# A change to a kernel

A Trainium2 kernel in raw Bass. Each change is traced through the code before it is run; then its result is given, and at the end why.

## The inputs

From the reference program:

~~~python
D_MODEL = 2048
BATCH = 1
SEQ = 256
DEPTH = 1
ATT_HEADS = 16
ATT_KV_HEADS = 2
HEAD_DIM = 64
ATT_WIDTH = ATT_HEADS * HEAD_DIM
KV_WIDTH = ATT_KV_HEADS * HEAD_DIM
GROUP = ATT_HEADS // ATT_KV_HEADS
WINDOW = 128
BLOCK = 128
ROT_DIM = HEAD_DIM // 4
ROPE_THETA = 500000.0
HG_HEADS = 8
HG_EXPAND = 128
HG_HEAD_V = 128
HG_F_WIDTH = HG_HEADS * HG_EXPAND
HG_V_WIDTH = HG_HEADS * HG_HEAD_V
CHUNK = 64
N_LB = DEPTH + 1
FFN_HIDDEN = ((8 * D_MODEL // 3 + 255) // 256) * 256
N_MOD = 6
IN_COLS = ATT_WIDTH + 2 * KV_WIDTH + 2 * HG_F_WIDTH + 2 * HG_V_WIDTH + 2 * D_MODEL
EPS = 1e-6
PLE_DIM = 256
ATT_HEAD_DIM = 64
ATT_WIDTH_2 = D_MODEL // 2
ATT_HEADS_2 = ATT_WIDTH_2 // ATT_HEAD_DIM
BAND_CHUNKS = 9
MAX_REL_DIST = 256
GLA_HEADS = 4
GLA_WIDTH = D_MODEL // 2
GLA_DV = GLA_WIDTH // GLA_HEADS
GLA_KEY_WIDTH = GLA_WIDTH // 2
GLA_DK = GLA_KEY_WIDTH // GLA_HEADS
GLA_GATE_RANK = 16
GLA_GATE_TAU = 16.0
MIX_WIDTH = ATT_WIDTH_2 + GLA_WIDTH
D_FF = 5632
CONV_WIDTH = 3
def setup_inputs(seed=0):
    out = dict(first_inputs(seed))
    for name, value in second_inputs(seed + 1).items():
        if name != "x":
            out[name + "_2"] = value
    return out
def setup_inputs(seed=0):
    import zlib
    import numpy as np
    out = dict(_drawn_inputs(seed))
    spreads = {}
    factors = {'attn_sinks': 2.68,
     'hg_lower_bounds': 3.502,
     'gla_norm_w_2': 3.563,
     'b_ffn_conv_2': 4.668,
     'norm_ple_w_2': 27.221,
     'att_rel_bias_2': 3.854}
    for name, (base, spread) in spreads.items():
        noise = np.random.default_rng([zlib.crc32(name.encode()), seed]).standard_normal(out[name].shape)
        drawn = base * np.exp(spread * noise) if base else spread * noise
        out[name] = __import__('jax').numpy.asarray(drawn.astype(out[name].dtype))
    for name, factor in factors.items():
        out[name] = (out[name] * factor).astype(out[name].dtype)
    return out
~~~

## The kernel

This version passes the check below. Parts that the changes do not touch are left out, as marked.

~~~python
from contextlib import ExitStack, contextmanager
import numpy as np
import concourse.bass as bass
from concourse import mybir
from concourse.alu_op_type import AluOpType as ALU
ACT = mybir.ActivationFunctionType
AX_X = mybir.AxisListType.X
F32 = mybir.dt.float32
F32R = mybir.dt.float32r
I32 = mybir.dt.int32
P = 128
TOK = 256
# ... lines 13 to 133 left out
        after = self.split_turn
# ... lines 135 to 138 left out
        return (self.split0 + i * self.split_turn + at, at % 4, after - at,
                2 * (self.n0 + i * self.turn + j) + h, b, h, full, self.units[j][3])
    def vector_items(self, i, idx):
        if idx >= len(self.halves):
            i, idx = i + 1, idx - len(self.halves)
        at = next(n for n, x in enumerate(self.items) if x[1:] == ("half", idx))
        found = []
        while True:
            number, kind, n = self.items[at]
            after = self.items[at + 1][0] if at + 1 < len(self.items) else 2 * self.turn
            found.append((kind, i, n, number, after - number))
            at += 1
            if at == len(self.items) or self.items[at][1] == "half":
                return found
    def mod_done(self, i, n):
        number = next(x[0] for x in self.items if x[1:] == ("mod", 4 * n + 3))
        return 8 + 2 * (self.n0 + i * self.turn) + number + 1
    def mod_sum(self, i, n):
        return self.mod_base // 4 + i * len(self.sums) + n
    def unit_number(self, i, j):
        return self.n0 + i * self.turn + j
    def done(self, i, g):
        g_, j, h, _ = self.halves[self.end[g] - 1]
        return 4 + self.split0 + i * self.split_turn + self.split_at[j] + h + 1
    def free(self, i, g):
        p = self.pair[g]
        return 1 + self.q0[p] + i * self.qper[p] + self.use[g]
    def freed(self, i, g):
        return self.free(i, g) + 1
class Plan:
    def __init__(self):
        self.n, self.split, self.fill, self.q, self.mod_units = 0, 0, [0] * 4, [0, 0], 0
        full = (KD, COLS)
        half = (ATT_W // P, COLS)
        self.first = Phase(self, 1, [full, full, (KD, 2 * KV_W), full], quarters=True)
        self.mix_in = Phase(self, 1, [None] * 4 + [full] * 7
                            + [full, half] * (2 * D // COLS) + [full] * (D // COLS),
                            mod=[0] * 4 + [2, 2, 2, 1, 1, 2, 2] + [0] * 4 + [2, 1] * 3
                            + [3, 1] * 3 + [4, 4, 4, 3])
        self.up1, self.down1 = [], []
        for _, n in FFN_PARTS:
            self.up1.append(Phase(self, n, [full, full]))
            self.down1.append(Phase(self, 2, [(4 * n, COLS), (4 * n, COLS)], mod=[0, 4]))
        self.mix_in2 = Phase(self, 1, [full] * 8 + [None] + [full] * 4
                             + [half] * (D // COLS))
        self.mix_out2 = Phase(self, D // COLS // 2, [half, half], pair0=1)
        self.proj = [Phase(self, 1, [(2 * PLE // P, COLS // 2)] * 2, pair0=1, tight=True)]
        self.up2, self.down2 = [], []
        for _, n in FFN_PARTS:
            self.up2.append(Phase(self, n, [full, full]))
            self.down2.append(Phase(self, 2, [(4 * n, COLS), (4 * n, COLS)]))
        self.proj.append(Phase(self, 1, [(2 * PLE // P, COLS // 2)] * 2, tight=True))
        self.ple = Phase(self, 1, [full] * (D // COLS))
ALL_BANKS = (1, 1, 1, 1)
SIDE = {
    (5, 0): [("rope", ALL_BANKS)],
    (5, 1): [("rope4", (1, 0, 0, 0))],
    (5, 2): [("attn0_s0", ALL_BANKS)],
    (6, 0): [("mod_in0", (0, 0, 0, 1))],
    (6, 1): [("attn0_t0", ALL_BANKS)],
    (6, 2): [("attn0_s1", ALL_BANKS)],
    (7, 0): [("attn0_v0", (1, 0, 0, 0))],
    (7, 1): [("attn0_t1", ALL_BANKS)],
    (7, 2): [("attn0_s2", ALL_BANKS)],
    (8, 0): [("attn0_v1", (1, 0, 0, 0))],
    (8, 1): [("attn0_t2", ALL_BANKS)],
    (8, 2): [("attn0_s3", ALL_BANKS)],
    (9, 0): [("attn0_v2", (1, 0, 0, 0)), ("mod_in1", (0, 0, 0, 1))],
    (9, 1): [("attn0_t3", ALL_BANKS)],
    (10, 0): [("attn0_v3", (1, 0, 0, 0))],
    (10, 1): [("att0", ALL_BANKS)],
    (10, 2): [("diag0", ALL_BANKS)],
    (11, 0): [("level0", ALL_BANKS)],
    (11, 1): [("mod_in2", (0, 0, 0, 1))],
    (11, 2): [("level1", ALL_BANKS)],
    (12, 1): [("level2", ALL_BANKS)],
    (13, 1): [("level3", ALL_BANKS)],
    (13, 2): [("level4", ALL_BANKS)],
    (15, 0): [("level5", ALL_BANKS)],
    (16, 1): [("rec0_k", ALL_BANKS)],
# ... lines 219 to 226 stand in the diff
    (25, 2): [("mod_in7", (0, 0, 0, 1))],
    (26, 0): [("merged_a", ALL_BANKS)],
    (26, 1): [("merged_b", (1, 1, 0, 0))],
    (27, 0): [("merged_c", (1, 1, 0, 0))],
    (27, 2): [("mod_in8", (0, 0, 0, 1))],
    (28, 1): [("mod_in9", (0, 0, 0, 1))],
    (29, 1): [("mod_in10", (0, 0, 0, 1))],
    (30, 1): [("mod_in11", (0, 0, 0, 1))],
}
LEVEL_EXP = {(10, 2): 0, (11, 0): 1, (11, 2): 2, (12, 1): 3, (13, 0): 4, (14, 0): 5}
LEVEL_FACTORS = {(10, 2): 0, (11, 1): 1, (12, 0): 2, (13, 0): 3, (13, 1): 4, (14, 1): 5}
LEVEL_GRAM = {(11, 0): 0, (11, 2): 1, (12, 1): 2, (13, 1): 3, (13, 2): 4, (15, 0): 5}
# ... lines 239 to 245 stand in the diff
    (2, 1): [("conv", ALL_BANKS)],
    (4, 0): [("low_rank", (0, 1, 0, 0))],
    (4, 2): [("attn1_s0", ALL_BANKS)],
    (5, 1): [("attn1_t0", ALL_BANKS)],
    (5, 2): [("attn1_s1", ALL_BANKS)],
    (6, 0): [("attn1_v0", (1, 0, 0, 0))],
    (6, 1): [("attn1_t1", ALL_BANKS)],
    (6, 2): [("attn1_s2", ALL_BANKS)],
    (7, 0): [("attn1_v1", (1, 0, 0, 0))],
    (7, 1): [("attn1_t2", ALL_BANKS)],
    (7, 2): [("attn1_s3", ALL_BANKS)],
    (9, 0): [("attn1_v2", (1, 0, 0, 0))],
    (9, 1): [("attn1_t3", ALL_BANKS)],
    (9, 2): [("gate", (1, 1, 0, 0))],
    (10, 0): [("attn1_v3", (1, 0, 0, 0))],
    (10, 1): [("att1", ALL_BANKS)],
    (11, 2): [("gla", (1, 1, 0, 0)), ("rec1_k", (0, 0, 1, 1))],
    (12, 1): [("ple", (1, 0, 0, 0))],
    (13, 0): [("rec1_u0", (1, 1, 0, 0)), ("rec1_u1", (0, 0, 1, 1))],
    (13, 1): [("rec1_u2", (1, 1, 0, 0))],
    (14, 0): [("rec1_o", ALL_BANKS)],
    (15, 1): [("heads1", ALL_BANKS)],
}
SCORES_2 = {(4, 2): 0, (5, 2): 1, (6, 2): 2, (7, 2): 3}
TURN_2 = {(5, 1): 0, (6, 1): 1, (7, 1): 2, (9, 1): 3}
VALUES_2 = {(6, 0): 0, (7, 0): 1, (9, 0): 2, (10, 0): 3}
def parts(phase, g):
    n = phase.end[g] - (phase.end[g - 1] if g else 0)
    return {8: [(0, 3), (3, 6), (6, 8)], 4: [(0, 2), (2, 4)], 0: []}[n]
def bank_uses(plan):
    uses = [("c", (1, 0, 0, 0)), ("norm0", (2, 2, 2, 2)), ("cols", (1, 0, 0, 0)), ("bias", (1, 0, 0, 0)),
            ("ada", (4, 0, 0, 0)), ("first_kv", (0, 1, 0, 0)), ("first_qh", (0, 0, 1, 1))]
    for at in sorted(SIDE):
        uses += SIDE[at]
    uses += [
        ("norm1", (2, 2, 2, 2)), ("up1_0", (FFN_PARTS[0][1],) * 4), ("mod_down0", (0, 0, 0, 2)),
        ("up1_1", (FFN_PARTS[1][1],) * 4), ("mod_down1", (0, 0, 0, 2)),
        ("norm2", (2, 2, 2, 2))]
    for at in sorted(SIDE_2):
        uses += SIDE_2[at]
    return uses + [
        ("norm3", (2, 2, 2, 2)), ("up2_0", (FFN_PARTS[0][1],) * 4),
        ("up2_1", (FFN_PARTS[1][1],) * 4),
        ("norm4", (2, 2, 2, 2))]
UNCOUNTED = ("first_kv", "first_qh", "up1_0", "up1_1", "up2_0", "up2_1")
def bank_bases(plan):
    at, full, base, full_base = [0] * 4, [0] * 4, {}, {}
    for name, uses in bank_uses(plan):
        base[name], full_base[name] = tuple(at), tuple(full)
        at = [a + u for a, u in zip(at, uses)]
        if name not in UNCOUNTED:
            full = [a + u for a, u in zip(full, uses)]
    return base, full_base
@contextmanager
def turns(eng, n, first=0):
    if n == first + 1:
        yield first
    else:
        with eng.Fori(first, n) as i:
            yield i
def build_program(nc, a, out):
    plan = Plan()
    bank0, bank_full0 = bank_bases(plan)
    with ExitStack() as ctx:
        def sb(name, shape, dt=F32):
            return ctx.enter_context(nc.sbuf_tensor(name, shape, dt))
        sems = {}
        def sem(name):
            if name not in sems:
                sems[name] = ctx.enter_context(nc.semaphore(name))
            return sems[name]
        X0 = -(-nc.sbuf_base // 32) * 32
        x = sb("x", [P, TT, D])
        tokbuf = sb("tokbuf", [P, TT, D])
        h_both = sb("h_both", [P, 2, KD, TOK], F32R)
        h_hi, h_lo = h_both[:, 0, :, :], h_both[:, 1, :, :]
        raw = sb("raw", [P, 4, KU, COLS])
        w_hi = sb("w_hi", [P, 4, 2, COLS], F32R)
        w_lo = sb("w_lo", [P, 4, 2, COLS], F32R)
        GATE0 = -(-nc.sbuf_base // 32) * 32
# ... lines 326 to 449 left out
        bank_full = [sem(f"bank_full{n}") for n in range(4)]
# ... lines 451 to 466 left out
        def filled(name, b, k=0):
            return bank_full0[name][b] + k + 1
# ... lines 469 to 478 left out
        def mod_bias_uses(ph, i, n):
            first, per = [0, 0], [0, 0]
            for other, *_ in MODS:
                now = [0, 0]
                for m in range(len(other.sums)):
                    now[mod_buffer(other, m)] += 1
                if other is ph:
                    per = now
                    break
                first = [f + other.iters * x for f, x in zip(first, now)]
            b = mod_buffer(ph, n)
            before = sum(mod_buffer(ph, m) == b for m in range(n))
            return first[b] + i * per[b] + before + 1
        def load_mod(sp, ph, i, j, q):
            n = q // 4
            place_ = mod_place(ph, n)
            g = mod_column(ph, i, n)
            if q % 4 == 0:
                s_ = ph.mod_sum(i, n) + 1 - ph.buffers
                if ph.iters > 1 or s_ > 0:
                    sp.wait_ge(sem("mod_summed"), s_)
                if ph.iters > 1:
                    sp.sem_inc(sem("slot_seen"), 1)
                b = mod_buffer(ph, n)
                sp.wait_ge(sem("mod_b_zero"), place_ + 1)
                sp.dma_start(mod_b[place_][0:1, b, :], a["b_ada"][:, bass.ds(g * COLS, COLS)]
                             ).then_inc(mod_b_full[b], 16)
            sp.wait_ge(split_lo, 2 * ph.unit_number(i, j) + 2)
            if ph.iters > 1:
                sp.sem_inc(sem("slot_seen"), 1)
            sp.dma_start(raw[:, j % 4], cut(w_ada, (q % 4) * KU, KU, g * COLS, COLS)
                         ).then_inc(raw_full[j % 4], 16)
        def add_mod(dve, ph, i, q, number, inc):
            n = q // 4
            place_ = mod_place(ph, n)
            j = number // 2
            acc = mod_acc[place_][:, mod_buffer(ph, n), :]
            done = 3 * (ph.mod_base + i * ph.mod_units + q)
            dve.wait_ge(raw_full[j % 4], 16 * (ph.fill0[j % 4] + i * ph.per[j % 4] + ph.occ[j] + 1))
            if q % 4 == 0:
                s_ = ph.mod_sum(i, n) + 1 - ph.buffers
                if ph.iters > 1 or s_ > 0:
                    dve.wait_ge(sem("mod_summed"), s_)
                dve.wait_ge(mod_b_full[mod_buffer(ph, n)], 16 * mod_bias_uses(ph, i, n))
            else:
                before = next(x[0] for x in ph.items if x[1:] == ("mod", q - 1))
                dve.wait_ge(split_lo, 8 + 2 * (ph.n0 + i * ph.turn) + before + 1)
            for k in range(KU):
                cc = cols[:, ROW["c"] + (q % 4) * KU + k:ROW["c"] + (q % 4) * KU + k + 1]
                if k:
                    dve.wait_ge(sem("mod_order"), done + k)
                start = mod_b[place_][:, mod_buffer(ph, n), :] if q % 4 == 0 and k == 0 else acc
                ins = nc.vector.scalar_tensor_tensor(acc, raw[:, j % 4, k, :], cc, start,
                                                     ALU.mult, ALU.add)
                if k < KU - 1:
                    ins.then_inc(sem("mod_order"), 1)
                else:
                    ins.then_inc(split_lo, inc)
        def sum_pe(pe, acc, o, as_rows):
            if as_rows:
                return pe.matmul(o, ones[:], acc, start=True, stop=True, skip_group_check=True)
            for f in range(4):
                part = slice(f * P, (f + 1) * P)
                mm = pe.matmul(o[:, f:f + 1], acc[:, part], ones[:, 0:1], start=(f == 0), stop=(f == 3),
                               skip_group_check=True)
            return mm
        def mod_bank(ph, i, n):
            name = mod_of(ph)
            if name == "mod_in":
                return f"mod_in{n}", 0
            return name, i * len(ph.sums) + n
        def mod_pe(pe, ph, i, g, only=None):
            for n, due in enumerate(ph.sums):
                if (due != g) if only is None else n != only:
                    continue
                place_ = mod_place(ph, n)
                b = mod_buffer(ph, n)
                stage, k = mod_bank(ph, i, n)
                pe.wait_ge(split_lo, ph.mod_done(i, n))
                pe.wait_ge(bank_free[3], fill(stage, 3, k))
# ... lines 559 to 572 stand in the diff
                else:
                    dst = gate_row[:, bass.ds((c % 4 + i) * COLS, COLS)]
                    ins = nc.vector.tensor_tensor(dst, dst, bank[:, 3, :], ALU.mult)
                ins.then_inc(bank_free[3], 1)
        def load_phase(sp, ph, source):
            with turns(sp, ph.iters) as i:
                for j, (g, k0, nk, ncol) in enumerate(ph.units):
                    if g == "mod":
                        load_mod(sp, ph, i, j, k0)
                        continue
                    sp.wait_ge(split_lo, 2 * ph.unit_number(i, j) + 2)
                    if ph.iters > 1:
                        sp.sem_inc(sem("slot_seen"), 1)
                    b = ph.buffer(j)
                    sp.dma_start(raw[:, b, 0:nk, 0:ncol], source(i, g, k0, nk, ncol)
                                 ).then_inc(raw_full[b], 16)
        def split_w_hi(act, ph, i, first, last):
            for idx in range(first, last):
                m, slot, inc, _, rs, h, full, ncol = ph.half(i, idx)
                act.wait_ge(raw_full[rs], full)
                act.wait_ge(w_used, m + 1)
                nc.scalar.activation(w_hi[:, slot, :, 0:ncol], raw[:, rs, 2 * h:2 * h + 2, 0:ncol],
                                     ACT.Copy).then_inc(split_hi, inc)
        def split_w_lo(dve, ph, i, first, last):
            for idx in range(first, last):
                m, slot, _, _, rs, h, full, ncol = ph.half(i, idx)
                for kind, turn, n, number, inc in ph.vector_items(i, idx):
                    if kind == "mod":
                        add_mod(dve, ph, turn, n, number, inc)
                        continue
                    dve.wait_ge(split_hi, m + 1)
                    nc.vector.tensor_tensor(w_lo[:, slot, :, 0:ncol],
                                            raw[:, rs, 2 * h:2 * h + 2, 0:ncol],
                                            w_hi[:, slot, :, 0:ncol].bitcast(F32),
                                            ALU.subtract).then_inc(split_lo, inc)
        def span(ph, g, final=False, part=None):
            first = (ph.end[g - 1] if g else 0) + 4
            last = ph.end[g] + 4
            if part is not None:
                first, last = first + part[0], first + part[1]
            if final:
                first, last = min(first, len(ph.halves)), min(last, len(ph.halves))
            return first, last
        def products(pe, ph, i, g, hi, lo, k_first=0, transposed=False, ready=None,
                     hidden=None, part=None):
            ps = psum[ph.pair[g]]
            start, stop = (ph.end[g - 1] if g else 0), ph.end[g]
            part = part or (0, stop - start)
            if part[0] == 0:
                pe.wait_ge(psum_free[ph.pair[g]], ph.free(i, g))
            for idx in range(start + part[0], start + part[1]):
                _, slot, inc, m, _, _, _, ncol = ph.half(i, idx)
                pe.wait_ge(split_lo, 8 + m + 1)
                if hidden and hidden[2] == 0 and idx % 2 == 0:
                    pe.wait_ge(hidden[0], hidden[1] + ph.halves[idx][3] // 4)
                if ready:
                    tile_ready(pe, ready, (k_first + ph.halves[idx][3]) // 2)
                for kk in range(2):
                    k = k_first + ph.halves[idx][3] + kk
                    first = idx == start and kk == 0
                    last = idx == stop - 1 and kk == 1
                    wh, wl = w_hi[:, slot, kk, :], w_lo[:, slot, kk, :]
                    if not transposed:
                        for t in range(TT):
                            o = ps[:, t, 0:ncol]
                            xh, xl = hi[:, k, t * P:(t + 1) * P], lo[:, k, t * P:(t + 1) * P]
                            pe.matmul(o, xh, wh[:, 0:ncol], start=first, stop=False,
                                      skip_group_check=True)
                            pe.matmul(o, xh, wl[:, 0:ncol], start=False, stop=False,
                                      skip_group_check=True)
                            mm = pe.matmul(o, xl, wh[:, 0:ncol], start=False, stop=last,
                                           skip_group_check=True)
                    else:
                        for f in range(-(-ncol // P)):
                            n = min(P, ncol - f * P)
                            o = ps[0:n, f // 2, (f % 2) * TOK:(f % 2 + 1) * TOK]
                            fh, fl = wh[:, f * P:f * P + n], wl[:, f * P:f * P + n]
                            pe.matmul(o, fh, hi[:, k, :], start=first and f % 2 == 0, stop=False,
                                      skip_group_check=True)
                            pe.matmul(o, fh, lo[:, k, :], start=False, stop=False,
# ... lines 653 to 696 left out
        def ada_dve(dve, q, u):
# ... lines 698 to 700 left out
            if u == 0 and q >= 2:
                dve.wait_ge(bank_full[0], filled("ada", 0, q - 2))
# ... lines 703 to 715 left out
        def first_h_dve(dve, chain, q):
            dve.wait_ge(bank_full[0], filled("ada", 0, q))
# ... lines 718 to 769 left out
        def transpose_pe(pe, stage, src, tiles, r=None, first=0):
            for b in range(tiles // 2):
                transpose_pair_pe(pe, stage, src, b, r, first)
        def transpose_pair_pe(pe, stage, src, b, r=None, first=0):
# ... lines 774 to 784 left out
        def up_products(pe, ph, i, g, stage, ready=None, part=(0, 8)):
# ... lines 786 to 820 left out
        def normed_products(pe, ph, stage, r, transposed=False, up=None):
# ... lines 822 to 830 left out
        def split_act(act, stage, hi, tiles, gain=None, shift=None, between=None, ahead=4):
            for b in range(tiles // 2):
# ... lines 833 to 839 left out
                act.wait_ge(bank_full[b % 4], filled(stage, b % 4, b // 4))
# ... lines 841 to 852 left out
        def gained_pair_act(act, stage, b, gain):
            act.wait_ge(bank_full[b % 4], filled(stage, b % 4, b // 4))
# ... lines 855 to 866 left out
        def split_dve(dve, stage, hi, lo, tiles, gain=None, shift=None, between=None, ahead=4):
# ... lines 868 to 872 left out
            if shift is not None:
                for b in range(tiles // 2):
                    dve.wait_ge(bank_full[b % 4], filled(stage, b % 4, b // 4))
# ... lines 876 to 976 left out
        def softmax_dve(dve, chain, r, b, s, mask):
            if r == 1:
                dve.wait_ge(sem("toep_masked"), 1)
            for hh in range(4):
                h = 4 * b + hh
                dve.wait_ge(bank_full[hh], filled(f"attn{r}_s{b}", hh))
# ... lines 983 to 1015 left out
        def turn_act(act, r, b, p_):
            if b:
                act.wait_ge(bank_full[0], filled(f"attn{r}_v{b - 1}", 0))
            for hh in range(4):
                act.wait_ge(bank_full[hh], filled(f"attn{r}_t{b}", hh))
# ... lines 1021 to 1036 left out
        def values_dve(dve, chain, r, b):
# ... lines 1038 to 1042 left out
            dve.wait_ge(bank_full[0], filled(f"attn{r}_v{b}", 0))
# ... lines 1044 to 1101 left out
        def recurrence_keys_act(act, r):
            heads, dv, _, _, kt, _, _, _, sq = REC[r]
            for b in range(2 * heads // 4):
                o = KEY_BANK[r] + b
                act.wait_ge(bank_full[o], filled(f"rec{r}_k", o))
# ... lines 1107 to 1109 left out
        def recurrence_squares_act(act, r):
            for b in range(4):
                act.wait_ge(bank_full[b], filled(f"rec{r}_o", b))
            nc.scalar.activation(junk[:], bank[:].rearrange("p b c -> p (b c)"), ACT.Square
                                 ).then_inc(sem(f"rec{r}_sq"), 1)
        def recurrence_states_dve(dve, r, chunks):
            heads, dv, _, _, _, _, _, st, _ = REC[r]
            per_bank = COLS // dv
            for c in chunks:
                for n in range(2):
                    b = 2 * (c % 2) + n
                    dve.wait_ge(bank_full[b], filled(f"rec{r}_u{c}", b))
# ... lines 1122 to 1287 left out
        def _(act):
# ... lines 1289 to 1295 left out
            for b in range(KD // 2):
                act.wait_ge(bank_full[b % 4], filled("norm0", b % 4, b // 4))
# ... lines 1298 to 1338 left out
            for g in range(4, len(ph.groups)):
                for s, part in enumerate(parts(ph, g)):
# ... lines 1341 to 1387 left out
                    if at == (5, 0):
                        for b in range(4):
                            act.wait_ge(bank_full[b], filled("rope", b))
# ... lines 1391 to 1393 left out
                    if at == (5, 1):
                        act.wait_ge(bank_full[0], filled("rope4", 0))
# ... lines 1396 to 1407 left out
                    if at == (19, 0):
                        split_act(act, "heads0", rec_hi, HG_W // P)
# ... lines 1410 to 1413 left out
                    if at == (22, 0):
                        act.wait_ge(sem("mod_summed"), FIRST_PLACE)
# ... lines 1416 to 1468 left out
            for g in range(len(ph.groups)):
                for s, part in enumerate(parts(ph, g)):
# ... lines 1471 to 1489 left out
                    if at == (4, 1):
                        act.wait_ge(bank_full[1], filled("low_rank", 1))
                        nc.scalar.activation(gate_lr[:], bank[0:RANK, 1, 0:TOK], ACT.Copy).then_inc(bank_free[1], 1)
                    if g <= 12 and s == 2:
# ... lines 1494 to 1513 left out
                        else:
                            act.wait_ge(bank_full[3], filled("attn1_s3", 3))
                            nc.scalar.activation(vg[:, :, (g - 11) * COLS:(g - 10) * COLS], ps[:], ACT.Copy
                                                 ).then_inc(free, 1)
                    if at == (12, 0):
                        act.wait_ge(bank_full[1], filled("gate", 1))
# ... lines 1520 to 1654 left out
        def _(dve):
            chain = Chain(dve, "dve_order")
            dve.sem_inc(split_lo, 8)
            dve.sem_inc(psum_free[0], 1)
            dve.sem_inc(psum_free[1], 1)
            for b in range(4):
                dve.sem_inc(bank_free[b], 1)
            dve.sem_inc(sem("hid_product"), 1)
            dve.sem_inc(sem("conv_tap0"), 1)
            dve.sem_inc(sem("ada_used"), 4)
            dve.wait_ge(bank_full[0], filled("c", 0))
            nc.vector.tensor_copy(cols[:, 0:KD], bank[:, 0, 0:KD]).then_inc(bank_free[0], 1)
            dve.wait_ge(bank_free[0], emptied("c", 0))
            def late_columns_dve():
                dve.wait_ge(bank_full[0], filled("cols", 0))
                nc.vector.tensor_copy(cols[:, KD:N_ROWS], bank[:, 0, KD:N_ROWS]).then_inc(bank_free[0], 1)
                dve.wait_ge(bank_free[0], emptied("cols", 0))
                dve.wait_ge(bank_full[0], filled("bias", 0))
# ... lines 1673 to 1730 left out
            def pick(stage, sc, mask, nbanks):
                for b in range(nbanks):
                    dve.wait_ge(bank_full[b], filled(stage, b))
# ... lines 1734 to 1745 left out
            for g in range(4, len(ph.groups)):
                for s, part in enumerate(parts(ph, g)):
# ... lines 1748 to 1764 left out
                    if at in MOD_SUM:
                        mod_dve(dve, ph, 0, g, MOD_SUM[at])
# ... lines 1767 to 1812 left out
                    if at == (19, 0):
                        split_dve(dve, "heads0", rec_hi, rec_lo, HG_W // P)
# ... lines 1815 to 1843 left out
            dve.sem_inc(psum_free[pair], 1)
# ... lines 1845 to 1850 left out
            for part, (g0, n) in enumerate(FFN_PARTS):
                ph = plan.up1[part]
                def up1_dve(i, begun=0):
# ... lines 1854 to 1858 left out
                    for n_ in range(2):
                        dve.sem_inc(psum_free[n_], 1)
# ... lines 1861 to 1865 left out
                    for b in range(4):
                        dve.sem_inc(bank_free[b], 1)
# ... lines 1868 to 1916 left out
            for g in range(len(ph.groups)):
                for s, part in enumerate(parts(ph, g)):
# ... lines 1919 to 1929 left out
                    if at == (9, 2):
                        for f in range(GLA_H):
                            if f % 2 == 0:
                                dve.wait_ge(bank_full[f // 2], filled("gate", f // 2))
# ... lines 1934 to 1960 left out
                    if at == (2, 2):
                        for b in range(4):
                            dve.wait_ge(bank_full[b], filled("conv", b))
# ... lines 1964 to 2007 left out
            for part, (g0, n) in enumerate(FFN_PARTS):
                ph = plan.up2[part]
                def up2_dve(i, begun=0):
                    for g in range(2):
# ... lines 2012 to 2016 left out
                        if g == 0:
                            for n_ in range(2):
                                dve.sem_inc(psum_free[n_], 1)
                        else:
                            for b in range(4):
                                dve.sem_inc(bank_free[b], 1)
# ... lines 2023 to 2098 left out
        def _(pool):
            chain = Chain(pool, "pool_order")
            pool.sem_inc(sem("hid_lo"), 1)
            pool.sem_inc(sem("hid2_lo"), 1)
            pool.sem_inc(sem("hid_ready"), 1)
# ... lines 2104 to 2141 left out
            pool.sem_inc(sem("masks_ready"), 1)
# ... lines 2143 to 2185 left out
            for b in range(4):
                pool.wait_ge(bank_free[b], emptied("heads0", b))
# ... lines 2188 to 2236 left out
        def _(pe):
            pe.sem_inc(w_used, 4)
# ... lines 2239 to 2274 left out
            for g in range(4, len(ph.groups)):
                for s, part in enumerate(parts(ph, g)):
                    at = g, s
                    if g in (20, 22, 24, 26):
                        products(pe, ph, 0, g, rec_hi, rec_lo, ready="heads0" if g == 20 else None, part=part)
# ... lines 2280 to 2300 left out
                    if at in MOD_SUM:
                        mod_pe(pe, ph, 0, g, MOD_SUM[at])
# ... lines 2303 to 2329 left out
                    if at == (19, 0):
                        pe.wait_ge(sem("heads0_ready"), 1)
                        transpose_pe(pe, "heads0", tokbuf, HG_W // P, first=D // 2 // P)
# ... lines 2333 to 2511 left out
~~~

## The check

Each version is built for the chip and then run in the instruction-level simulator with its race detector on. The run must end, and the outputs must be finite and agree with the reference within bounds. A version can fail by a data race, a semaphore race, a deadlock, NaN or inf, wrong values, a read of memory that it has not written, or a refusal by the build. The simulator fills memory that was never written with NaN and refuses most reads of bytes that still belong to an earlier tile.

## Change 1, to the kernel above

~~~diff
--- before.py
+++ after.py
@@ -219,8 +219,8 @@
     (17, 0): [("rec0_u0", (1, 1, 0, 0)), ("rec0_u1", (0, 0, 1, 1))],
     (17, 1): [("rec0_u2", (1, 1, 0, 0))],
     (17, 2): [("rec0_o", ALL_BANKS)],
+    (18, 2): [("mod_in3", (0, 0, 0, 1))],
     (19, 0): [("heads0", ALL_BANKS)],
-    (19, 2): [("mod_in3", (0, 0, 0, 1))],
     (20, 1): [("mod_in4", (0, 0, 0, 1))],
     (21, 2): [("mod_in5", (0, 0, 0, 1))],
     (23, 2): [("mod_in6", (0, 0, 0, 1))],
@@ -239,7 +239,7 @@
 SCORES = {(5, 2): 0, (6, 2): 1, (7, 2): 2, (8, 2): 3}
 TURN = {(6, 1): 0, (7, 1): 1, (8, 1): 2, (9, 1): 3}
 VALUES = {(7, 0): 0, (8, 0): 1, (9, 0): 2, (10, 0): 3}
-MOD_SUM = {(6, 0): 0, (9, 0): 1, (11, 1): 2, (19, 2): 3, (20, 1): 4, (21, 2): 5, (23, 2): 6, (25, 2): 7,
+MOD_SUM = {(6, 0): 0, (9, 0): 1, (11, 1): 2, (18, 2): 3, (20, 1): 4, (21, 2): 5, (23, 2): 6, (25, 2): 7,
            (27, 2): 8, (28, 1): 9, (29, 1): 10, (30, 1): 11}
 MERGED = [("merged_a", b) for b in range(4)] + [("merged_b", b) for b in range(2)] + [("merged_c", b) for b in range(2)]
 SIDE_2 = {
@@ -559,14 +559,13 @@
                 o = bank[:, 3, :]
                 sum_pe(pe, mod_acc[place_][:, b, :], o, not 12 <= MOD_COLUMNS[mod_of(ph)][n] < 20
                        ).then_inc(bank_full[3], 1)
-                pe.wait_ge(bank_full[3], filled(stage, 3, k))
-                pe.sem_inc(sem("mod_summed"), 1)
         def mod_dve(dve, ph, i, g, only=None):
             for n, due in enumerate(ph.sums):
                 if (due != g) if only is None else n != only:
                     continue
                 stage, k = mod_bank(ph, i, n)
                 dve.wait_ge(bank_full[3], filled(stage, 3, k))
+                dve.sem_inc(sem("mod_summed"), 1)
                 c = MOD_COLUMNS[mod_of(ph)][n]
                 if 12 <= c < 20:
                     ins = nc.vector.tensor_copy(mod_cols[:, 4 * c:4 * c + 4], bank[:, 3, 0:4])
~~~

### Trace

**Step 1, the hunks.**
- SIDE: the key of `mod_in3`, use `(0, 0, 0, 1)`, goes from (19, 2) to (18, 2), so bank 3 counts it before `heads0` instead of after.
- MOD_SUM: sum 3 goes from (19, 2) to (18, 2), for both PE and DVE.
- `mod_pe`: loses its wait on `bank_full[3]` and its increment of `mod_summed`.
- `mod_dve`: increments `mod_summed` after its own wait on `bank_full[3]`. Semaphores touched: `mod_summed`, `bank_full[3]`, `bank_free[3]`.

**Step 2, does moving the increment lose an ordering?**
The old PE pair said that the matmul reading `mod_acc` was complete. DVE now waits `dve.wait_ge(bank_full[3], filled(stage, 3, k))`, an increment attached to the same matmul, before `dve.sem_inc(sem("mod_summed"), 1)`. The PSUM page says that an increment attached to the engine instruction fires on completion. The reader of `mod_acc` is therefore finished when `mod_summed` rises, and the load of `mod_b` and the next accumulation are still protected. Only DVE is shown incrementing it now, in its queue order. No race follows.

**Step 3, can DVE wait for its own later increment?**
`add_mod` waits `mod_summed` for `ph.mod_sum(i, n) + 1 - ph.buffers` on DVE. That makes the order of sums within DVE matter. The value of `buffers` stands in left-out lines; 2 is taken as likely. The mod counts per group in `mix_in` are: g4..g10 = 2,2,2,1,1,2,2; g11..g14 = 0; g15..g20 = 2,1,2,1,2,1; g21..g26 = 3,1,3,1,3,1; g27..g30 = 4,4,4,3. The totals after groups are 12 at g10, 14 at g15, 15 at g16, 17 at g17, 18 at g18, 20 at g19, 21 at g20, 24 at g21 and 48 at g30.
- First: sum 2 starts with q=8 in g9 and needs 1; sum 0 is at (6, 0). Fine.
- Middle: sum 5 starts with q=20 in g20 and needs 4, which is sum 3. `span` runs four halves ahead, so the g20 halves are split during g19. With sum 3 at (19, 2) that could come too late, which explains the move to an earlier place.
- Last: sum 11 starts with q=44, the last mod unit of g29, and needs 10, which is sum 9 at (28, 1). Fine.
Data readiness at the new place: q=15 is the 16th unit, in g17, so it is done before g18 ends.

**Step 4, is (18, 2) a place that the loops visit?**
The groups are `[None] * 4 + [full] * 7 + [full, half] * (2 * D // COLS) + [full] * (D // COLS)`. Products take `ncol` up to 512, and four PSUM banks of 512 fp32 agree with COLS = 512, so the pair repeats 8 times, over g11..g26. g11 is full, g12 half, and so on: odd groups are full, even ones half. Hence g18 is `half = (ATT_W // P, COLS)`, with 1024 / 128 = 8 k tiles.
Each half covers two k tiles (`for kk in range(2)`), so a full group of 16 has 8 halves and g18 has 4. `parts` gives `4: [(0, 2), (2, 4)]`, two entries, so `enumerate` yields s = 0 and 1 only. The other keys agree: at even groups from 12 on only 0 and 1 are used (among them (12, 1), (16, 1), (20, 1), (28, 1) aside as full, (26, 0), (26, 1)), while s = 2 falls on odd ones. (18, 2) is never visited.

**Step 5, what follows from the missing stage?**
Both engines use `if at in MOD_SUM:` inside `for s, part in enumerate(parts(ph, g))`. Neither runs sum 3: PE issues no matmul, DVE no evacuation, and `bank_full[3]`, `bank_free[3]` and `mod_summed` each miss one increment.
`bank_bases`, however, walks `for at in sorted(SIDE): uses += SIDE[at]` with no regard to visits, and counts `mod_in3` in bank 3 ahead of `heads0`. At (19, 0) PE runs `transpose_pe(pe, "heads0", ...)`. Its bank wait is in left-out lines, but the printed `mod_pe` shows the form, `bank_free[3] >= fill(stage, 3, k)`, which counts earlier uses. It stands one short for bank 3.
Independently, ACT's `filled("heads0", 3)` is one above what PE's heads0 fill can give.

**Step 6, is there a second block?**
DVE at q=20 needs `mod_summed` 4 if two buffers are used and has 3. The next increment is its own, at (20, 1), behind that wait. Separately, PE's sum 4 waits on bank 3 as well. No other increment on bank 3 is printed between (18, 1) and (19, 0) that could fill the gap; those in the FFN loops come behind the stuck code.

**Step 7, weighing.**
The moved increment is sound; the new key names a third part of a group that has two. The stage is counted but never issued, so the waits around `heads0` cannot be met on any schedule. No wrong value reaches an output before that. The forecast is a deadlock at about group 19.

Verdict before the run: it deadlocks (chance of passing: 3 in 100).

### Result

The version deadlocked.

~~~text
DeadlockException: Deadlock detected!
simulate(): machine quiescent with 45 timeline(s) still parked — deadlock:
  core 0 I-12190: parked on SemWait { wait: SyncWait { sync_type: semaphore, id: 116, ant_name: Some("bank_free3"), wait_mode: sem_ge_imm, wait_value: Some(28), wait_reg: None }, receive_overhead_ns: 29 }
  core 0 I-12
~~~

## Trying a fix

Steps 4 and 5 found it: (18, 2) is never visited. The message's wait for 28 on `bank_free3` fits `heads0` behind 27 counted bank 3 uses, `mod_in3` included; the skipped stage leaves 27. The message is cut after its first waiter. Repair: a visited key, (19, 0).

~~~diff
--- before.py
+++ after.py
@@ -220,6 +220,5 @@
     (17, 1): [("rec0_u2", (1, 1, 0, 0))],
     (17, 2): [("rec0_o", ALL_BANKS)],
-    (18, 2): [("mod_in3", (0, 0, 0, 1))],
-    (19, 0): [("heads0", ALL_BANKS)],
+    (19, 0): [("mod_in3", (0, 0, 0, 1)), ("heads0", ALL_BANKS)],
     (20, 1): [("mod_in4", (0, 0, 0, 1))],
     (21, 2): [("mod_in5", (0, 0, 0, 1))],
@@ -240,5 +239,5 @@
 TURN = {(6, 1): 0, (7, 1): 1, (8, 1): 2, (9, 1): 3}
 VALUES = {(7, 0): 0, (8, 0): 1, (9, 0): 2, (10, 0): 3}
-MOD_SUM = {(6, 0): 0, (9, 0): 1, (11, 1): 2, (18, 2): 3, (20, 1): 4, (21, 2): 5, (23, 2): 6, (25, 2): 7,
+MOD_SUM = {(6, 0): 0, (9, 0): 1, (11, 1): 2, (19, 0): 3, (20, 1): 4, (21, 2): 5, (23, 2): 6, (25, 2): 7,
            (27, 2): 8, (28, 1): 9, (29, 1): 10, (30, 1): 11}
 MERGED = [("merged_a", b) for b in range(4)] + [("merged_b", b) for b in range(2)] + [("merged_c", b) for b in range(2)]
~~~

PE and DVE both visit (19, 0), and both print `if at in MOD_SUM:` ahead of the `heads0` work, so the list order matches the bank order. Group 20's first halves are split only from (19, 1) on, so sum 3 comes before the wait at q=20. The risk is a left-out line that frees `rec0_o` later on DVE within (19, 0), which would deadlock again; a release during group 18 is more likely. Chance of passing: 80 in 100.

The patched version passed the check.

The run confirms that sum 3 is issued and counted at (19, 0), and that the left-out release of `rec0_o`, on which the forecast guessed, does not block it; the patched version was not run on a chip. The patch cures the fault and keeps the moved increment. It gives up only the place (18, 2), which could not be visited. The two hunks were not tested separately. By the printed code the SIDE hunk leaves the order in `bank_uses` as it was, `mod_in3` just ahead of `heads0`, so it is the MOD_SUM hunk that issues the missing sum.

## Why change 1 failed

The deciding rule comes from the code: `bank_bases` counts every stage in SIDE, whatever its key, so each counted stage must also be issued, in the counted order. MOD_SUM issues the sum, so its key must be one that the loops over `enumerate(parts(ph, g))` visit; in the printed code the key in SIDE only sorts the counts. Before the change both keys were (19, 2), in a full group with three parts. A chip would hang too: the Trainium skill's page on debugging hangs lists unsatisfiable semaphore waits as a cause, and no printed increment that could fill the gap can be reached.

The trace in hindsight. Step 4 decided it, and step 5 gave the count that the message bears out. Step 5 wrongly places the loop over SIDE in `bank_bases`; it stands in `bank_uses`, whose list `bank_bases` sums. The finding does not depend on it. In step 4's list of even keys, "aside as full" holds of (28, 1) alone. Step 3 took `buffers` as 2 from left-out lines, and step 6's block of DVE at q=20 rests on the same guess; the message does not settle it. In the patched version sum 3 is issued at (19, 0), ahead of that wait. Step 5 inferred the left-out wait of `transpose_pe`, and the message fits it.

To carry over. When a table entry that issues work at a (group, part) is moved, check that the loop visits the new key given that group's number of halves, because here bank counts are summed over every stage whether it is issued or not.
